# A change to a kernel

A Trainium2 kernel in raw Bass. Each change is traced through the code before it is run; then its result is given, and at the end why.

## The inputs

From the reference program:

~~~python
D_MODEL = 1024
BATCH = 1
SEQ = 128
DEPTH = 2
DEC_BATCH = 1
DEC_SEQ = 512
PAST_LEN = 128
GRID_W = 64
N_EVEN = (DEPTH + 1) // 2
N_ODD = DEPTH // 2
HA = 4
DKA = 128
DVA = 128
CHUNK_A = 64
HB = 4
DKB = 128
DVB = 128
CONV_K = 3
CHUNK_B = 64
HC = 16
KVH = 4
HD = 64
WINDOW = 128
QBLOCK = 128
ROPE_THETA = 10000.0
N_GROUPS = 4
EXPERTS_PER_GROUP = 4
N_EXPERTS = N_GROUPS * EXPERTS_PER_GROUP
TOP_K_IN_GROUP = 2
EXPERT_FF = 256
DN_ALPHA = (2 * DEPTH) ** 0.25
DN_BETA = (8 * DEPTH) ** -0.25
LN_EPS = 1e-5
EVEN_SPLIT_WIDTHS = (HA * DKA, HA * DKA, HA * DVA, HA * DVA, 4 * HA,
                     2 * HB * DKB + HB * DVB, HB * DVB, 2 * HB, 2 * HB)
EVEN_IN = sum(EVEN_SPLIT_WIDTHS)
EVEN_OUT = HA * DVA + HB * DVB
kernel_name = 'bidir_mlstm_deltanet_window_gqa_hmoe_step'
~~~

The reference program's inputs, by name, type and shape:

~~~text
x_prompt: float32 [1, 128, 1024]
x_sample: float32 [1, 512, 1024]
c: float32 [1, 1024]
c_ctx: float32 [1024]
state_mlstm_c: float32 [1, 1, 2, 4, 128, 128]
state_mlstm_n: float32 [1, 1, 2, 4, 128]
state_mlstm_m: float32 [1, 1, 2, 4]
state_delta: float32 [1, 1, 2, 4, 128, 128]
cache_k: float32 [1, 1, 4, 128, 64]
cache_v: float32 [1, 1, 4, 128, 64]
w_mod: float32 [2, 1024, 6144]
b_mod: float32 [2, 6144]
ln_g: float32 [2, 2, 1024]
ln_b: float32 [2, 2, 1024]
w_in_even: float32 [1, 1024, 4128]
mlstm_gate_b: float32 [1, 2, 2, 4]
mlstm_norm_g: float32 [1, 512]
delta_conv_w: float32 [1, 3, 1536]
delta_a_log: float32 [1, 2, 4]
delta_dt_bias: float32 [1, 2, 4]
delta_norm_g: float32 [1, 512]
w_out_even: float32 [1, 1024, 1024]
w_qkv_odd: float32 [1, 1024, 1536]
attn_sink: float32 [1, 16]
w_out_odd: float32 [1, 1024, 1024]
w_grp: float32 [2, 1024, 4]
b_grp: float32 [2, 4]
w_erouter: float32 [2, 4, 1024, 4]
b_erouter: float32 [2, 4, 4]
w_gate: float32 [2, 16, 1024, 256]
w_up: float32 [2, 16, 1024, 256]
w_down: float32 [2, 16, 256, 1024]
~~~

## The kernel

This version passes the check below. Parts that the changes do not touch are left out, as marked.

~~~python
import concourse.bass as bass
from concourse import mybir
from contextlib import ExitStack
import numpy as np
D = 1024
P = 128
KT = D // P
TILES = 5
T = TILES * P
LAT = T - P
HEADS = 4
HW = HEADS * P
DEPTH = 2
EVEN_IN = 4128
NEXP, GRP, EPG, FF = 16, 4, 4, 256
# ... lines 16 to 26 left out
BANKS = 8
PIECES = 4
GROUPS = [(l, q) for l in range(DEPTH) for q in range(3)]
SMALLS = 2456
# ... lines 31 to 36 stand in the diff
    m[C_ID] = p == f
    m[C_FLIP] = p + f == P - 1
# ... lines 39 to 47 left out
def masks():
# ... lines 49 to 51 left out
def iotas():
# ... lines 53 to 77 left out
DURING = ((), ((0, 0), (1, 0)), ((0, 1),), ((1, 1),), ((0, 2),))
def fills(stage, step):
# ... lines 80 to 86 stand in the diff
    piece = plan.get(stage, {}).get(step)
    return [("mod",) + piece] if piece else []
def pieces(stage):
    return [item for step in range(10) for item in fills(stage, step) if item[0] == "mod"]
def unit_fills(stage, step):
    out = []
    for item in fills(stage, step):
        if item[0] == "modT":
            out.append(item)
        elif item[3] == 0:
            out.append(("open",) + item[1:3])
# ... lines 98 to 103 stand in the diff
    out = [(("mod", 0, 0, j), j) for j in range(PIECES - 1)] + [(("in", "gates"), 3), (("mod", 0, 0, PIECES - 1), 3)]
    for n, name in enumerate(("qa", "ka", "va", "oa", "vd", "kd", "qd", "zb")):
# ... lines 106 to 112 stand in the diff
def unit_order():
    u = [("cT",)]
    u += [("convT",)]
    def hT(l, tiles):
        return [("hT", l, t, g) for t in tiles for g in range(2)]
# ... lines 118 to 142 left out
    def router(l):
        out = []
        for t in range(TILES + 1):
            if t < TILES:
                out += [("h2T", l, t, g) for g in range(2)]
            if t:
# ... lines 149 to 156 stand in the diff
    for t in range(TILES):
        u += out_tile(1, t)
    u += router(1)
    return u
def bank_plan(events):
    bank_of, occupant, last, pinned = {}, {}, [None] * BANKS, []
    units, at = [], 0
# ... lines 164 to 169 stand in the diff
            pinned.append(at)
# ... lines 171 to 175 left out
        if e[0] != "mod":
            while at in pinned:
                at = (at + 1) % BANKS
# ... lines 179 to 188 left out
        if e[0] != "mod":
            at = (at + 1) % BANKS
    return units, bank_of, occupant
def build(nc, ins, outs):
# ... lines 193 to 197 left out
    with ctx:
# ... lines 199 to 202 left out
        X = sb("X", [P, TILES, D])
        HT = sb("HT", [P, KT, T])
        SLOTS = sb("SLOTS", [P, NSLOT, SLOT])
        CST = sb("CST", [P, N_CONST, P])
        MB = sb("MB", [P, 3, P], mybir.dt.bfloat16)
        Z = sb("Z", [P, 6 * 2560])
# ... lines 209 to 222 left out
        PS = ctx.enter_context(nc.psum_tensor("PS", [P, BANKS, 512], f32))
        at = [0]
# ... lines 225 to 229 left out
        ident, flip, ones = CST[:, C_ID, :], CST[:, C_FLIP, :], CST[:, C_ONES, :]
        SCR = SLOTS[:, 2, :]
        PRE = Z[:, 12800:15360].rearrange("p (m t) -> p m t", m=4)
        BCF = BC[:, :, :].rearrange("p a b -> p (a b)")
        CN = Z[:, 12800:14864].rearrange("p (s u v) -> p s u v", s=2, u=2 * HEADS)
        SD = BCF[:, 2048:4096].rearrange("p (s u v) -> p s u v", s=2, u=2 * HEADS)
        csil = small(KT * 32)
        MODT = [small(KT * 4).rearrange("p (k j) -> p k j", k=KT) for _ in range(DEPTH)]
# ... lines 238 to 244 stand in the diff
        graw = small(TILES * 32).rearrange("p (t c) -> p t c", t=TILES)
        raw_at = at[0]
# ... lines 247 to 293 left out
        mask_in = SCR[:, 4 * P:7 * P].rearrange("p (n c) -> p n c", n=3)
# ... lines 295 to 376 left out
        NG = routing(1).bitcast(i32)
# ... lines 378 to 381 left out
        IOTA = small(73)
        STACK = IOTA[:, 41:73]
# ... lines 384 to 420 left out
        const_loaded = sem("const_loaded")
        x_loaded = sem("x_loaded")
# ... lines 423 to 425 left out
        unit_done = sem("unit_done")
        unit_out = sem("unit_out")
# ... lines 428 to 461 left out
        gain_loaded = sem("gain_loaded")
# ... lines 463 to 482 left out
        rows_gathered = [[sem(f"rows_gathered{l}_{n}") for n in range(3)] for l in range(DEPTH)]
        xt_done = sem("xt_done")
# ... lines 485 to 515 left out
        for item, slot in weight_loads():
# ... lines 517 to 528 left out
        def last_in_slot(n):
            return max(m for m in range(n) if slot_of(m) == slot_of(n))
# ... lines 531 to 537 stand in the diff
                s = slot_of(load_no[item] + j)
                count[s] += 16 * dmas_of(item)
                arrived_at[load_no[item] + j] = count[s]
        for item in (("in", "gates"), ("mod", 0, 0, PIECES - 1)):
# ... lines 542 to 564 left out
        def slot_cols(n, k, cols):
            item = item_of[n]
            if item == ("mod", 0, 0, 2):
                s = SLOTS[:, 2, 1024:5120]
            elif item == ("in", "gates"):
                s = SLOTS[:, 2, 5120:5376]
            else:
                s = SLOTS[:, slot_of(n), :] if slot_of(n) < NSLOT else Z
            return s[:, 0:k * cols].rearrange("p (k c) -> p k c", k=k)
        w_in = ins["w_in_even"][0].rearrange("(k p) n -> p k n", p=P)
        in_at = {"qa": 0, "ka": 512, "va": 1024, "oa": 1536, "qd": 2064, "kd": 2576, "vd": 3088, "zb": 3600}
# ... lines 576 to 582 stand in the diff
                        sp.wait_ge(ml_done[d], 1)
                    sp.dma_start(outs[2][0, 0].rearrange("d h k v -> k (d h) v"), CN[:, 0, :, 0:P]).then_inc(states_stored, 16)
                    sp.dma_start(outs[3][0, 0].rearrange("d h k -> k (d h)"), CN[:, 0, :, P],
                                 allow_slow_non_contiguous=True).then_inc(states_stored, 16)
                if item == ("wout", 0, 1):
# ... lines 588 to 591 left out
                                 allow_slow_non_contiguous=True).then_inc(states_stored, 16)
                    for d in range(2):
# ... lines 594 to 600 stand in the diff
                        sp.wait_ge(mod_done, pieces_before(*before[1:]) + 1)
                    elif first_moe <= m < first_moe + ETILES:
                        sp.wait_ge(down_done, m - first_moe + 1)
                    else:
                        sp.wait_ge(unit_done, unit_no[last_unit(item_of[m])] + 1)
# ... lines 606 to 608 left out
                if kind == "mod":
                    _, l, q, j = item
# ... lines 611 to 614 left out
                    sp.dma_start(slot_cols(n, 2, 2048), w[:, 2 * j:2 * j + 2, cols]).then_inc(a, 16)
                elif item == ("in", "gates"):
                    dst = slot_cols(n, KT, 32)
                    sp.dma_start(dst[:, :, 0:16], w_in[:, :, 2048:2064]).then_inc(a, 16)
                    sp.dma_start(dst[:, :, 16:32], w_in[:, :, 4112:4128]).then_inc(a, 16)
                elif kind == "in":
                    c = in_at[item[1]]
# ... lines 622 to 628 stand in the diff
                    sp.dma_start(slot_cols(n, KT, 512), w[:, :, c * 512:(c + 1) * 512]).then_inc(a, 16)
                elif kind == "wout":
                    _, l, c = item
                    w = ins["w_out_odd"][0].rearrange("(b s i d) n -> s d b i n", b=2, s=2, i=4)
                    for side in range(2):
                        for b in range(2):
                            sp.dma_start(slot_cols(n, KT, 512)[HD * side:HD * side + HD, 4 * b:4 * b + 4],
# ... lines 636 to 649 left out
            def sync_moe(l):
# ... lines 651 to 654 left out
                if l == 0:
                    sp.wait_ge(unit_done, unit_no[("modT", 1)] + 1)
# ... lines 657 to 667 left out
                for u in range(3):
                    sp.wait_ge(unit_done, unit_no[last_unit(item_of[last_in_slot(n0 + u)])] + 1)
# ... lines 670 to 687 left out
                count_ = sp.value_load(NG[0:1, 0:1], min_val=NEXP, max_val=ETILES)
# ... lines 689 to 697 left out
                with sp.Fori(0, TAIL) as j:
# ... lines 699 to 716 stand in the diff
            for t in range(TILES):
                sp.wait_ge(ln_done, 2 * TILES + t + 1)
                dst = outs[0][0] if t == 0 else outs[1][0, (t - 1) * P:t * P, :]
                sp.dma_start(dst, X[:, t, :]).then_inc(x_stored, 16)
            sp.wait_ge(x_stored, 16 * TILES)
        @block.gpsimd
        def _(pool):
# ... lines 724 to 740 left out
            pool.memset(eps[:, 1:2], 1e-6).then_inc(pool_const, 1)
# ... lines 742 to 748 stand in the diff
            pool.dma_start(CN[:, 1, :, P], ins["state_mlstm_n"][0, 0].rearrange("d h k -> k (d h)"),
                           allow_slow_non_contiguous=True).then_inc(state_loaded, 16)
            pool.dma_start(LNT[:, 0, :], ins["ln_g"][0, 1].rearrange("(k p) -> p k", p=P),
# ... lines 752 to 757 stand in the diff
                for d in range(2):
# ... lines 759 to 765 left out
                    pool.tensor_tensor(heads(mlb(d, 2)), values_one(tile_at(d, s)), col(w, P + 1), ALU.mult)\
# ... lines 767 to 773 stand in the diff
            def first_mask(j, d):
# ... lines 775 to 832 left out
            def pool_moe(l):
# ... lines 834 to 851 left out
                def spread(k, at_, u):
# ... lines 853 to 865 left out
                count_ = pool.value_load(NG[0:1, 0:1], min_val=NEXP, max_val=ETILES)
# ... lines 867 to 902 left out
                pool.wait_ge(rows_spread[l], 16 * count_)
# ... lines 904 to 911 left out
            pool.wait_ge(unit_out, unit_no[("qkv", 2, 0)] + 1)
# ... lines 913 to 924 left out
            residual_tiles(1)
# ... lines 926 to 939 stand in the diff
                return PS[:, bank_of[name], :]
            b = take(("cT",))
            act.activation(csil.rearrange("p (k v r) -> p k v r", k=KT, v=2),
                           b[:, 0:16].rearrange("p (v k) -> p k v", v=2).unsqueeze(3).to_broadcast([P, KT, 2, 16]),
                           ACT.Silu).then_inc(unit_out, 1)
            b = take(("convT",))
            act.activation(convw, b[:, 0:36], ACT.Copy).then_inc(unit_out, 1)
            def mod_out(l, q):
# ... lines 948 to 951 left out
                act.activation(MSUM[:, g % 2, :], b, ACT.Copy).then_inc(unit_out, 1)
                if q:
                    act.wait_ge(unit_out, unit_no[("mod", l, q)] + 1)
                    act.dma_start(mod_dram[l, 4 * q:4 * q + 4].rearrange("g v n -> (g v) n"), MSUM[0:P:16, g % 2, :])\
                        .then_inc(mod_stored, 16)
            def mod_columns(l):
                b = take(("modT", l)).rearrange("p (q m g v r) -> p m g q v r", q=4, m=2, g=2, v=2)
                for m in range(2):
                    i = act.activation(MODT[l][:, :, 2 * m:2 * m + 2].rearrange("p (g q) v -> p g q v", g=2), b[:, m, :, :, :, 0],
                                       ACT.Copy, bias=float(m))
                i.then_inc(unit_out, 1)
            def fill(stage, step):
                for item in fills(stage, step):
                    if item[0] == "modT":
                        mod_columns(item[1])
                    elif item[3] == PIECES - 1:
                        mod_out(*item[1:3])
            def modulate(l, t):
                v = min(t, 1)
                for g in range(2):
                    b = take(("hT", l, t, g))
                    for q in range(4):
                        k = 4 * g + q
                        i = act.activation(HT[:, k, t * P:(t + 1) * P], b[:, q * P:(q + 1) * P], ACT.Identity,
                                           bias=MODT[l][:, k, v:v + 1], scale=MODT[l][:, k, 2 + v:3 + v])
                    i.then_inc(unit_out, 1)
# ... lines 978 to 989 left out
            mod_columns(0)
            act.wait_ge(unit_out, unit_no[("modT", 0)] + 1)
            modulate(0, 0)
            for k in range(KT):
                b = take(("hTlat", k))
                act.activation(HT[:, k, P:T], b, ACT.Identity, bias=MODT[0][:, k, 1:2], scale=MODT[0][:, k, 3:4])\
# ... lines 996 to 1002 stand in the diff
            act.activation(zexp, zabs, ACT.Exp, scale=-1.0).then_inc(act_order, 1)
# ... lines 1004 to 1008 left out
            for d in range(2):
                b = take(("cs", d))
                act.activation(CS[:, 40 * d:40 * d + 40], b[:, 0:40], ACT.Copy).then_inc(unit_out, 1)
            b = take(("ce",))
            act.activation(CE, b[:, 0:80], ACT.Copy).then_inc(unit_out, 1)
            for name, dst in (("rowf", ROWF), ("rowi", ROWI)):
                for d in range(2):
                    for part, (a, e) in enumerate(((0, 512), (512, T))):
                        b = take((name, d, part))
                        act.activation(dst[:, d, a:e], b[0:4, 0:e - a], ACT.Copy).then_inc(unit_out, 1)
            feature_major("ka", KTR, P ** -0.5)
            b = take(("mcol", 0))
            act.activation(MC[:, 0:20], b[:, 0:20], ACT.Copy).then_inc(unit_out, 1)
            b = take(("mcol", 1))
            act.activation(rev, b[:, 0:20], ACT.Copy).then_inc(unit_out, 1)
            b = take(("mflip",))
            act.activation(MC[:, 20:40], b[:, 0:20], ACT.Copy).then_inc(unit_out, 1)
            b = take(("mvb",))
            act.activation(MVB, b[:, 0:56], ACT.Copy).then_inc(unit_out, 1)
            act.wait_ge(arg_ready, 1)
            act.activation(EX[:, :, :], ARG[:, :, :], ACT.Exp).then_inc(exp_ready, 1)
            for t in range(TILES):
                b = take(("tm", "va", t))
                act.activation(values_one(t)[:, :, 0:P], heads(b), ACT.Copy)
                act.activation(values_one(t)[:, :, P], CST[:, C_ONES, 0:HEADS], ACT.Copy).then_inc(unit_out, 1)
                fill("va", t)
            for t in range(TILES):
                b = take(("ktok", "a", t))
                act.activation(KTOK[:, t, :], b, ACT.Copy).then_inc(unit_out, 1)
# ... lines 1038 to 1073 left out
            for t in range(TILES):
                b = take(("vtok", t))
                act.activation(VTOK[:, t, :], b, ACT.Copy).then_inc(unit_out, 1)
# ... lines 1077 to 1080 left out
            for t in range(TILES):
                b = take(("ktok", "d", t))
                act.activation(KTOK[:, t, :], b, ACT.Copy).then_inc(unit_out, 1)
# ... lines 1084 to 1101 left out
            def first_product(j, n, d):
                act.wait_ge(dl_p1[d], 6 * j + n)
                if n < 6:
                    act.activation(P1S[d], by_head(PS[:, 2 * d, :]), ACT.Copy).then_inc(dl_p1s[d], 1)
# ... lines 1106 to 1108 left out
            def inverse_out(j, n, d):
                act.wait_ge(dl_x[d], 6 * j + n + 1)
                act.activation(XT[d, PAIRS[j]], by_head(PS[:, 2 * d + 1, :]), ACT.Copy).then_inc(dl_xs[d], 1)
# ... lines 1112 to 1125 left out
            for t in range(TILES):
                act.wait_ge(ya_done, t + 1)
                act.activation(HT[:, 0:4, t * P:(t + 1) * P], by_head(PS[:, t % 4, :]), ACT.Copy).then_inc(ya_out, 1)
# ... lines 1129 to 1150 left out
            def y_tile(t):
                b = take(("yB", t))
                act.activation(HT[:, 4:8, t * P:(t + 1) * P], by_head(b), ACT.Copy).then_inc(unit_out, 1)
            def out_tile(l, t):
                for n in range(2):
# ... lines 1156 to 1159 left out
                    act.activation(YO[n], b, ACT.Copy).then_inc(unit_out, 1)
# ... lines 1161 to 1166 left out
            def act_moe(l):
                for t in range(TILES + 1):
# ... lines 1169 to 1173 left out
                    if t:
                        b = take(("rtT", l, t - 1))
                        act.activation(RTS[:, (t - 1) % 2, :], b[:, 0:P], ACT.Copy).then_inc(unit_out, 1)
                b = take(("iota", l))
                act.activation(iota_row, b[:, 0:P], ACT.Copy).then_inc(unit_out, 1)
# ... lines 1179 to 1181 left out
                act.activation(RK, b[:, 0:160], ACT.Copy).then_inc(unit_out, 1)
# ... lines 1183 to 1191 left out
                def rows_out(i, u, q):
# ... lines 1193 to 1196 left out
                    act.activation(YE[:, u, 512:1024], PS[:, 6, :], ACT.Copy, scale=WSLOT[:, bass.ds(i, 1)]).then_inc(ye2_ready, 1)
                act.wait_ge(unit_out, unit_no[("tok", l)] + 1)
                act.wait_ge(routed, l + 1)
                count_ = act.value_load(NG[0:1, 0:1], min_val=NEXP, max_val=ETILES)
# ... lines 1201 to 1229 left out
            def scale_rows(l, t):
                act.wait_ge(ln_shift, TILES * l + t + 1)
                act.activation(X[:, t, :], X[:, t, :], ACT.Identity, scale=lnr[:, t:t + 1], bias=lnb[:, t:t + 1])\
                    .then_inc(ln_scaled, 1)
            act_moe(0)
            act.wait_ge(unit_out, unit_no[("modT", 1)] + 1)
            def take_qkv(n, t):
                b = take(("qkv", n, t))
                if n < 2:
                    act.activation(QR[:, t, 512 * n:512 * n + 512], b, ACT.Copy, scale=HD ** -0.5).then_inc(unit_out, 1)
                else:
                    act.activation(KD[:, t, :, :], b[:, 0:256].rearrange("p (g i) -> p g i", g=KVH), ACT.Copy)
                    act.activation(V[:, t, :], b[:, 256:512], ACT.Copy).then_inc(unit_out, 1)
            act.wait_ge(rotated, 1)
# ... lines 1244 to 1252 stand in the diff
                for r in range(2):
                    b = take(("kT", t, r))
                    act.activation(KTT[r][:, :, t * P:(t + 1) * P], b.rearrange("p (g c) -> p g c", g=KVH), ACT.Copy)\
# ... lines 1256 to 1269 left out
            def take_transposed(n):
# ... lines 1271 to 1274 left out
                act.activation(PTB[:, n % 4, 0:w], PS[:, 4 + n % 2, 0:w], ACT.Copy).then_inc(pt_out, 1)
# ... lines 1276 to 1289 left out
            for t in range(TILES):
                scale_rows(1, t)
        @block.vector
        def _(dve):
            count = {}
            def done(i, s=dve_order):
                count[s.name] = count.get(s.name, 0) + 1
# ... lines 1297 to 1303 stand in the diff
            dve.wait_ge(pool_const, 7)
# ... lines 1305 to 1407 left out
            def gated(y, g):
                for t in range(TILES):
                    v = y[:, t, :]
                    done(tt(heads(v), heads(v), col(rstd[:, 4 * t:4 * t + 4], P), ALU.mult))
                    done(tt(v, v, GAIN[:, g, :], ALU.mult))
# ... lines 1413 to 1419 stand in the diff
                    dve.wait_ge(unit_out, unit_no[("fm", name, m, 1)] + 1)
# ... lines 1421 to 1423 left out
                    for a, e in ((0, P), (P, T)):
# ... lines 1425 to 1612 left out
            def dve_moe(l):
                done(dve.tensor_copy(UPIB, CST[:, C_UPI, :]))
                done(dve.tensor_copy(ONESB, ones))
                dve.wait_ge(unit_done, unit_no[("rt", l)] + 1)
# ... lines 1617 to 1652 left out
                dve.wait_ge(unit_out, unit_no[("rank", l)] + 1)
# ... lines 1654 to 1696 left out
                dve.wait_ge(unit_done, unit_no[("tok", l)] + 1)
# ... lines 1698 to 1726 left out
                def hidden(i, u):
                    dve.wait_ge(ht_done, i + (ETILES * l + 1))
                    dve.tensor_copy(HID[:, u], PS[:, 7, 0:256].rearrange("p (m c) -> p m c", m=2)).then_inc(ht_out, 1)
# ... lines 1730 to 1736 left out
                count_ = dve.value_load(NG[0:1, 0:1], min_val=NEXP, max_val=ETILES)
                for i in range(6):
# ... lines 1739 to 1745 left out
                    hidden(i, i % 3)
                    if i < TILES:
                        scaled_residual(i)
                with dve.Fori(2, MAIN) as j:
                    for u in range(3):
                        gated_values(3 * j + u, u)
                        rows_out(3 * j + (u - 1), (u - 1) % 3, j + (u - 1) // 3)
# ... lines 1753 to 1760 stand in the diff
                        u = (NEXP + v) % 3
                        with dve.If(3 * j + (NEXP + v) < count_):
                            gated_values(3 * j + (NEXP + v), u)
                            hidden(3 * j + (NEXP + v), u)
# ... lines 1765 to 1809 left out
            for t in range(1, TILES):
                dve.wait_ge(unit_out, unit_no[("qkv", 2, t)] + 1)
                done(rotate(KD[:, t, :, :], KVH, t), rotated)
            for n in range(2):
                for t in range(TILES):
                    dve.wait_ge(unit_out, unit_no[("qkv", n, t)] + 1)
# ... lines 1816 to 1855 left out
        def _(pe):
            def begin(name):
                if occupant[name] is not None:
                    pe.wait_ge(unit_out, occupant[name] + 1)
                return PS[:, bank_of[name], :]
            def out_of(name):
                pe.wait_ge(unit_out, unit_no[name] + 1)
            def weights(item):
# ... lines 1864 to 1870 stand in the diff
            pe.transpose(b[:, 0:36], convrow, CST[0:36, C_ID, 0:36]).then_inc(unit_done, 1)
            def mod_piece(l, q, j):
                b = begin(("mod", l, q)) if j == 0 else PS[:, bank_of[("mod", l, q)], :]
                n = load_no[("mod", l, q, j)]
                pe.wait_ge(slot_arrived[slot_of(n)], arrived_at[n])
                w = slot_cols(n, 2, 2048)
                if j == 0:
                    for g in range(4):
                        pe.matmul(b[32 * g:32 * g + 32, :], CST[0:4, C_ID, g:g + 1].to_broadcast([4, 32]),
                                  SLOTS[0:4, slot_of(n), 4096:4608], start=True, stop=False)
                last = PIECES - 1
                for k in range(2):
                    for g in range(4):
# ... lines 1884 to 1908 stand in the diff
                    for h in range(2):
                        b = begin(("fm", name, m, h))
                        for k in range(KT):
                            i = pe.matmul(b[:, 0:320], w[:, k, m * P:(m + 1) * P], HT[:, k, 320 * h:320 * h + 320],
                                          start=(k == 0), stop=(k == KT - 1))
                        i.then_inc(unit_done, 1)
                    fill(name, m)
                    if m == 0 and first is not None:
                        first()
            def token_major(name, first=None, before=None):
                w, s = weights(("in", name))
                for t in range(TILES):
# ... lines 1921 to 1926 left out
                    i.then_inc(unit_done, 1)
                    fill(name, t)
                    if t == 0 and first is not None:
                        first()
            def head_transposes(name, src):
                for t in range(TILES):
                    b = begin(name + (t,))
                    for h in range(HEADS):
# ... lines 1935 to 1962 stand in the diff
            for d in range(2):
                b = begin(("cs", d))
                pe.matmul(b[:, 0:40], CST[:, (C_UPI, C_LOI)[d], :], LF[:, 40 * d:40 * d + 40], start=True, stop=True)\
                    .then_inc(unit_done, 1)
            b = begin(("ce",))
            pe.matmul(b[:, 0:80], ones, LF, start=True, stop=True).then_inc(unit_done, 1)
            for name, src, c in (("rowf", v8(LF), 0), ("rowi", raw4, 0)):
                for d in range(2):
                    for part, steps in enumerate((range(4), range(4, 5))):
# ... lines 1972 to 1974 left out
                        i.then_inc(unit_done, 1)
            feature_major("ka")
            for d in range(2):
# ... lines 1978 to 1981 left out
                i.then_inc(unit_done, 1)
            b = begin(("mflip",))
            out_of(("mcol", 1))
            pe.matmul(b[:, 0:20], flip, rev, start=True, stop=True).then_inc(unit_done, 1)
            b = begin(("mvb",))
            pe.wait_ge(mex_ready, 1)
            pe.matmul(b[:, 0:56], CST[0:4, C_ONES, :], MEX[0:4, :], start=True, stop=True).then_inc(unit_done, 1)
# ... lines 1989 to 2039 left out
            def square_sums(name, first):
                for m in range(4):
                    for h in range(2):
                        b = begin(("ssq", name, m, h))
                        pe.wait_ge(sq_ready, first + m + 1)
                        pe.matmul(b[:, 0:320], ones, SQ[:, m, 320 * h:320 * h + 320], start=True, stop=True)\
                            .then_inc(unit_done, 1)
# ... lines 2047 to 2109 left out
            def start_inverse(j, d):
# ... lines 2111 to 2114 left out
                pe.matmul(by_head(b), ident, CM[d][0], start=False, stop=True).then_inc(dl_p2[d], 1)
# ... lines 2116 to 2199 left out
            def y_tile(nth, t):
# ... lines 2201 to 2204 left out
                i.then_inc(unit_done, 1)
            def out_tile(l, t):
                for n in range(2):
                    w, _ = weights(("wout", l, n))
# ... lines 2209 to 2211 left out
                    i.then_inc(unit_done, 1)
                    fill(f"out{l}", 2 * t + n)
            y_tile(0, 0)
            out_of(("yB", 0))
            for t in range(TILES):
                if t + 1 < TILES:
# ... lines 2218 to 2223 stand in the diff
                    out_of(("rtT", l, t))
                    if t == 0:
                        begin(("rt", l))
                    return pe.matmul(scores_at[:, 20 * t:20 * t + 20], RTS[:, t % 2, :], STACK[:, 0:20], start=True, stop=True)
                for t in range(TILES + 1):
                    if t < TILES:
                        pe.wait_ge(h2_ready, TILES * l + t + 1)
                        for g in range(2):
# ... lines 2232 to 2234 left out
                            i.then_inc(unit_done, 1)
                    if t:
# ... lines 2237 to 2239 left out
                        for k in range(KT):
                            g = 32 * (k % 4)
                            i = pe.matmul(b[g:g + 32, 0:P], RW32[k], H2T[:, k, (t - 1) * P:t * P], start=(k < 4), stop=(k >= 4))
                        i.then_inc(unit_done, 1)
                    if t > 1:
                        logits(t - 2)
# ... lines 2246 to 2253 stand in the diff
                    pe.matmul(b[:, 16 * (t + 1):80].rearrange("p (t e) -> p t e", e=16), ONESB,
# ... lines 2255 to 2260 stand in the diff
                i.then_inc(unit_done, 1)
                out_of(("tok", l))
                n0 = load_no[("moe", l)]
# ... lines 2264 to 2281 left out
                def hidden(i, u):
                    pe.wait_ge(hid_ready, i + (ETILES * l + 1))
                    for m in range(2):
                        x = pe.transpose(PS[:, 7, m * P:(m + 1) * P], HIDR[:, u, m * P:(m + 1) * P], ident)
                    x.then_inc(ht_done, 1)
                def down(i, u, first=False):
                    pe.wait_ge(ht_out, i + (ETILES * l + 1))
                    w = SLOTS[:, u, 4096:6144].rearrange("p (k c) -> p k c", k=2)
                    for h in range(2):
                        if not first and not h:
                            pe.wait_ge(ye2_ready, i + ETILES * l)
                        for m in range(2):
# ... lines 2294 to 2299 stand in the diff
                    transposes(i + 1, (i + 1) % 3, (i + 1) // 3)
                    if i:
                        down(i - 1, i - 1, i == 1 and not l)
                    hidden(i, i)
                pe.wait_ge(routed, l + 1)
                count_ = pe.value_load(NG[0:1, 0:1], min_val=NEXP, max_val=ETILES)
# ... lines 2306 to 2317 left out
                with pe.Fori(0, TAIL) as j:
                    for v in range(3):
                        i = 3 * j + (NEXP + v)
                        u = (NEXP + v) % 3
                        with pe.If(i < count_):
                            gate_up(i, u, j + (NEXP + v) // 3)
                            transposes(3 * j + (NEXP + v + 1), (u + 1) % 3, j + (NEXP + v + 1) // 3)
                            hidden(i, u)
                            down(i, u)
                        with pe.Else():
                            pe.wait_ge(xt_done, 3 * j + (NEXP + v + 1 + (ETILES + 1) * l))
                            pe.sem_inc(xt_done, 1)
                            for moved in (gu_done, ht_done, down_done):
# ... lines 2331 to 2338 stand in the diff
                out_of(("hT", 1, t, 1))
                for k in range(KT):
                    i = pe.matmul(b, HT[:, k, t * P:(t + 1) * P], w[:, k, :], start=(k == 0), stop=(k == KT - 1))
                i.then_inc(unit_done, 1)
# ... lines 2343 to 2349 stand in the diff
                    fill(f"qkv{n}", t)
            out_of(("qkv", 2, 0))
            for t in range(TILES + 1):
# ... lines 2353 to 2356 left out
                for r in range(2):
# ... lines 2358 to 2361 left out
                    i.then_inc(unit_done, 1)
            for t in range(TILES):
                for g in range(2):
# ... lines 2365 to 2368 left out
                    i.then_inc(unit_done, 1)
# ... lines 2370 to 2448 left out
    arrays, ins = {}, {}
# ... lines 2450 to 2452 left out
        ins[name] = nc.dram_tensor(f"in_{name}", a.shape, _mybir.dt.from_np(a.dtype), kind="ExternalInput").ap()
# ... lines 2454 to 2458 left out
~~~

## The check

Each version is built for the chip and then run in the instruction-level simulator with its race detector on. The run must end, and the outputs must be finite and agree with the reference within bounds. A version can fail by a data race, a semaphore race, a deadlock, NaN or inf, wrong values, a read of memory that it has not written, or a refusal by the build. The simulator fills memory that was never written with NaN and refuses most reads of bytes that still belong to an earlier tile.

## Change 1, to the kernel above

~~~diff
--- before.py
+++ after.py
@@ -31,6 +31,7 @@
 C_ID, C_FLIP, C_UPI, C_LOI, C_ONES = range(5)
 C_LEV = (5, 12)
 N_CONST = 19
+FIRST_CONST = 5
 def constants():
     p, f = np.meshgrid(np.arange(P), np.arange(P), indexing="ij")
     m = np.zeros((N_CONST, P, P), np.float32)
@@ -80,7 +81,7 @@
     plan = {"qa": {2: (0, 1, 0)}, "ka": {0: (0, 1, 1), 2: (0, 1, 2)}, "va": {2: (0, 1, 3)},
             "oa": {2: (0, 2, 0)}, "vd": {2: (0, 2, 1)}, "kd": {2: (0, 2, 2)}, "qd": {2: (0, 2, 3)},
             "out0": {1: (1, 0, 0), 3: (1, 0, 1), 5: (1, 0, 2), 7: (1, 0, 3)},
-            "qkv2": {0: (1, 1, 0), 2: (1, 1, 1), 4: (1, 1, 2)}, "qkv0": {1: (1, 1, 3), 3: (1, 2, 0)},
+            "join": {0: (1, 1, 0)}, "qkv2": {1: (1, 1, 1), 3: (1, 1, 2)}, "qkv0": {1: (1, 1, 3), 3: (1, 2, 0)},
             "qkv1": {0: (1, 2, 1), 1: (1, 2, 2), 3: (1, 2, 3)}}
     if (stage, step) == ("out0", 8):
         return [("modT", 1)]
@@ -98,6 +99,8 @@
         elif item[3] == PIECES - 1:
             out.append(item[0:3])
     return out
+def rows_ahead(t):
+    return ((0,), (1, 2), (3,), (4,), ())[t]
 def weight_loads():
     def mod(name, slot):
         return [(piece, slot) for piece in pieces(name)]
@@ -106,7 +109,7 @@
         out += [(("in", name), (n + 1) % 2)] + mod(name, n % 2)
     out += [(("wout", 0, 0), 0), (("wout", 0, 1), 1)] + mod("out0", 2)
     out += [(("moe", 0), 0)]
-    out += [(("qkv", 2), 1), (("qkv", 0), 2)] + mod("qkv2", 0) + [(("qkv", 1), 0)] + mod("qkv0", 1) + mod("qkv1", 1)[0:1] + mod("qkv1", 2)[1:]
+    out += mod("join", 0) + [(("qkv", 2), 1)] + mod("qkv2", 0)[0:1] + [(("qkv", 0), 2)] + mod("qkv2", 0)[1:] + [(("qkv", 1), 0)] + mod("qkv0", 1) + mod("qkv1", 1)[0:1] + mod("qkv1", 2)[1:]
     out += [(("wout", 1, 0), 1), (("wout", 1, 1), 2)]
     out += [(("moe", 1), 0)]
     return out
@@ -149,8 +152,9 @@
                 out.append(("rtT", l, t - 1))
         return out + [("iota", l), ("rt", l), ("rank", l), ("tok", l)]
     u += router(0)
+    u += unit_fills("join", 0)
     u += [x for n in (2, 0, 1) for t in range(TILES)
-          for x in (hT(1, range(2) if t == 0 else range(t + 1, min(t + 2, TILES))) if n == 2 else [])
+          for x in (hT(1, rows_ahead(t)) if n == 2 else [])
           + [("qkv", n, t)] + unit_fills(f"qkv{n}", t)]
     u += [("kT", t, r) for t in range(TILES + 1) for r in range(2)]
     u += [("qT", t, g) for t in range(TILES) for g in range(2)]
@@ -164,6 +168,8 @@
     for e in events:
         if e == ("tm", "oa", 0):
             at = 0
+        if e == ("open", 1, 1):
+            at = BANKS - 1
         if e[0] == "h2T" and e[2:] == (0, 0):
             open_bank = ("rt", e[1])
             bank_of[open_bank], occupant[open_bank] = at, last[at]
@@ -238,7 +244,7 @@
         convw = small(36)
         MSUM = SLOTS[:, 0, 5120:6144].rearrange("p (b c) -> p b c", b=2)
         GAIN = SLOTS[:, 1, 4608:5632].rearrange("p (g c) -> p g c", g=2)
-        GATEST = Z[0:32, 7680:7680 + T]
+        GATEST = Z[:, 7680:7680 + T]
         SG = [SLOTS[:, 0, 4608:5120], SLOTS[:, 1, 5632:6144]]
         SQ = SCR[:, 0:2560].rearrange("p (m t) -> p m t", m=4)
         NRM = SCR[:, 2560:5120].rearrange("p (m t) -> p m t", m=4)
@@ -531,7 +537,7 @@
         def dmas_of(item):
             if item == ("in", "gates") or item[0:2] == ("wout", 1):
                 return 2 if item[0] == "in" else 4
-            return 3 if item[0] == "moe" else 2 if item[0] == "mod" and item[3] == 0 else 1
+            return 3 if item[0] == "moe" else 2 if item[0] == "qkv" or item[0] == "mod" and item[3] == 0 else 1
         arrived_at, count = {}, [0] * (NSLOT + 1)
         for item in loads:
             for j in range(ETILES if item[0] == "moe" else 1):
@@ -576,7 +582,7 @@
         block = ctx.enter_context(nc.Block())
         @block.sync
         def _(sp):
-            def load(item):
+            def load(item, halves=range(2)):
                 n = load_no[item]
                 if item == pieces("vd")[0]:
                     for d in range(2):
@@ -594,7 +600,7 @@
                         sp.wait_ge(dl_xs[d], 7 * TILES)
                 elif item == pieces("out0")[0]:
                     sp.wait_ge(yb_var, TILES)
-                elif n > PIECES:
+                elif n > PIECES and 0 in halves:
                     m = last_in_slot(n)
                     before = item_of.get(m)
                     if before and before[0] == "mod" and before[3] < PIECES - 1:
@@ -622,7 +628,9 @@
                     sp.dma_start(slot_cols(n, KT, 512), w_in[:, :, c:c + 512]).then_inc(a, 16)
                 elif kind == "qkv":
                     w = ins["w_qkv_odd"][0].rearrange("(k p) n -> p k n", p=P)
-                    sp.dma_start(slot_cols(n, KT, 512), w[:, :, item[1] * 512:(item[1] + 1) * 512]).then_inc(a, 16)
+                    for h in halves:
+                        k = slice(4 * h, 4 * h + 4)
+                        sp.dma_start(slot_cols(n, KT, 512)[:, k], w[:, k, item[1] * 512:(item[1] + 1) * 512]).then_inc(a, 16)
                 elif kind == "wout" and item[1] == 0:
                     _, l, c = item
                     w = ins["w_out_even"][0].rearrange("(k p) n -> p k n", p=P)
@@ -699,18 +707,21 @@
                     for v in range(3):
                         load_extra(j, v)
                 return count_
-            def load_rows(l, count_):
+            def load_rows(l, count_, behind_two=None):
                 sp.wait_ge(rows_spread[l], 16 * count_)
                 for t in range(TILES):
                     for c in range(2):
                         a = c * T + t * P
                         sp.dma_start(YT[c][:, t, :], yg_dram[a:a + P, :]).then_inc(y_loaded[t], 16)
+                    if t == 1 and behind_two is not None:
+                        behind_two()
             spread = sync_moe(0)
             later = loads[loads.index(("moe", 0)) + 1:-1]
             load(later[0])
-            load_rows(0, spread)
+            load(later[1], (0,))
+            load_rows(0, spread, lambda: load(later[1], (1,)))
             load_router(1)
-            for item in later[1:]:
+            for item in later[2:]:
                 load(item)
             spread = sync_moe(1)
             load_rows(1, spread)
@@ -742,7 +753,7 @@
             pool.memset(lcoef, -1.0).then_inc(pool_const, 1)
             pool.memset(CN[:, 0], 0.0).then_inc(pool_const, 1)
             pool.memset(SD[:, 0], 0.0).then_inc(pool_const, 1)
-            pool.wait_ge(x_loaded, 32)
+            pool.wait_ge(x_loaded, 64)
             pool.wait_ge(unit_done, unit_no[("mod", 0, 0)] + 1)
             pool.dma_start(CN[:, 1, :, 0:P], ins["state_mlstm_c"][0, 0].rearrange("d h k v -> k (d h) v")).then_inc(state_loaded, 16)
             pool.dma_start(SD[:, 1], ins["state_delta"][0, 0].rearrange("d h k v -> k (d h) v")).then_inc(state_loaded, 16)
@@ -752,6 +763,7 @@
                            allow_slow_non_contiguous=True).then_inc(lnt_loaded, 16)
             pool.dma_start(LNT[:, 1, :], ins["ln_b"][0, 1].rearrange("(k p) -> p k", p=P),
                            allow_slow_non_contiguous=True).then_inc(lnt_loaded, 16)
+            pool.dma_start(CST[:, FIRST_CONST:N_CONST, :], ins["consts"][:, FIRST_CONST:N_CONST, :]).then_inc(gain_loaded, 16)
             pool.dma_start(GAIN[:, 0, :], ins["mlstm_norm_g"][0].partition_broadcast(P)).then_inc(gain_loaded, 16)
             pool.dma_start(GAIN[:, 1, :], ins["delta_norm_g"][0].partition_broadcast(P)).then_inc(gain_loaded, 16)
             for s in range(TILES):
@@ -767,7 +779,7 @@
                         .then_inc(ml_vw[d], 1)
             pool.wait_ge(var_ready, 1)
             pool.tensor_tensor(rstd, st20, half, ALU.pow).then_inc(rstd_ready, 1)
-            pool.wait_ge(gain_loaded, 32)
+            pool.wait_ge(gain_loaded, 48)
             for t in range(TILES):
                 pool.wait_ge(unit_out, unit_no[("tm", "zb", t)] + 1)
                 pool.tensor_tensor(ZG[t], ZG[t], by_head(GAIN[:, 1, :]), ALU.mult).then_inc(gate_scaled, 1)
@@ -926,14 +938,14 @@
             pool_moe(1)
         @block.scalar
         def _(act):
-            act.dma_start(CST[:, :, :], ins["consts"]).then_inc(const_loaded, 16)
+            act.dma_start(CST[:, 0:FIRST_CONST, :], ins["consts"][:, 0:FIRST_CONST, :]).then_inc(const_loaded, 16)
             act.dma_start(cin[0:8, :], ins["c_ctx"].rearrange("(k p) -> k p", p=P)).then_inc(const_loaded, 16)
             act.dma_start(cin[8:16, :], ins["c"][0].rearrange("(k p) -> k p", p=P)).then_inc(const_loaded, 16)
             act.dma_start(convrow, ins["delta_conv_w"][0].rearrange("j (m p) -> (j m) p", p=P)).then_inc(const_loaded, 16)
-            act.dma_start(IOTA, ins["iotas"]).then_inc(const_loaded, 16)
-            act.dma_start(mask_in, ins["masks"]).then_inc(const_loaded, 16)
             act.dma_start(X[:, 0, :], ins["x_prompt"][0]).then_inc(x_loaded, 16)
             act.dma_start(X[:, 1:TILES, :], ins["x_sample"][0].rearrange("(t p) n -> p t n", p=P)).then_inc(x_loaded, 16)
+            act.dma_start(IOTA, ins["iotas"]).then_inc(x_loaded, 16)
+            act.dma_start(mask_in, ins["masks"]).then_inc(x_loaded, 16)
             def take(name):
                 n = unit_no[name]
                 act.wait_ge(unit_done, n + 1)
@@ -996,7 +1008,7 @@
                     .then_inc(unit_out, 1)
             for h in range(2):
                 b = take(("gatesT", h))
-                act.activation(GATEST[:, 320 * h:320 * h + 320], b[0:32, 0:320], ACT.Copy).then_inc(unit_out, 1)
+                act.activation(GATEST[:, 320 * h:320 * h + 320], b[:, 0:320], ACT.Copy).then_inc(unit_out, 1)
             b = take(("gates",))
             act.activation(graw, b[:, 0:32 * TILES].rearrange("p (t c) -> p t c", t=TILES), ACT.Copy).then_inc(unit_out, 1)
             act.wait_ge(gate_abs, 1)
@@ -1244,9 +1256,12 @@
             for n in (2, 0, 1):
                 for t in range(TILES):
                     if n == 2:
-                        for a in (range(2) if t == 0 else range(t + 1, min(t + 2, TILES))):
+                        if t == 0:
+                            scale_rows(0, 0)
+                        for a in rows_ahead(t):
+                            modulate(1, a)
+                        for a in rows_ahead(t + 1) if t + 1 < TILES else ():
                             scale_rows(0, a)
-                            modulate(1, a)
                     take_qkv(n, t)
                     fill(f"qkv{n}", t)
             for t in range(TILES + 1):
@@ -1297,7 +1312,7 @@
                 i.then_inc(s, 1)
                 dve.wait_ge(s, count[s.name])
             tt, ts, stt = dve.tensor_tensor, dve.tensor_scalar, dve.scalar_tensor_tensor
-            dve.wait_ge(const_loaded, 96)
+            dve.wait_ge(x_loaded, 64)
             done(dve.tensor_copy(MB[:, :, :], mask_in), masks_ready)
             dve.wait_ge(unit_out, unit_no[("gates",)] + 1)
             dve.wait_ge(small_loaded, 64)
@@ -1413,7 +1428,7 @@
                     dve.wait_ge(unit_out, unit_no[("tm", "oa", t)] + 1)
                     done(tt(v, v, SG[t % 2], ALU.mult), gate_used)
             dve.wait_ge(rstd_ready, 1)
-            dve.wait_ge(gain_loaded, 32)
+            dve.wait_ge(gain_loaded, 48)
             gated(YA, 0)
             def conv(name, dst, g, first):
                 for m in range(4):
@@ -1753,8 +1768,8 @@
                         hidden(3 * j + u, u)
                 i = NEXP - 1
                 gated_values(i, i % 3)
+                hidden(i, i % 3)
                 rows_out(i - 1, (i - 1) % 3, (i - 1) // 3)
-                hidden(i, i % 3)
                 rows_out(i, i % 3, i // 3)
                 with dve.Fori(0, TAIL) as j:
                     for v in range(3):
@@ -1864,7 +1879,7 @@
                 n = load_no[item]
                 pe.wait_ge(slot_arrived[slot_of(n)], arrived_at[n])
                 return slot_cols(n, KT, 32 if item == ("in", "gates") else 512), slot_of(n)
-            pe.wait_ge(const_loaded, 96)
+            pe.wait_ge(const_loaded, 64)
             b = begin(("cT",))
             pe.transpose(b[:, 0:16], cin, CST[0:16, C_ID, 0:16]).then_inc(unit_done, 1)
             b = begin(("convT",))
@@ -1884,25 +1899,27 @@
                         i = pe.matmul(b[32 * g:32 * g + 32, :], csil[:, 32 * (2 * j + k):32 * (2 * j + k) + 32],
                                       w[:, k, 512 * g:512 * g + 512], start=False, stop=(j == last and k == 1))
                 i.then_inc(unit_done if j == last else mod_done, 1)
-            def mod_columns(l):
+            def mod_columns(l, finished=1):
                 g = GROUPS.index((l, 0))
                 b = begin(("modT", l))
                 out_of(("mod", l, 0))
                 for q in range(4):
                     i = pe.transpose(b[:, q * P:(q + 1) * P], MSUM[:, g % 2, q * P:(q + 1) * P], ident)
-                i.then_inc(unit_done, 1)
+                i.then_inc(unit_done, finished)
             def fill(stage, step):
                 for item in fills(stage, step):
                     if item[0] == "modT":
                         mod_columns(item[1])
                     else:
                         mod_piece(*item[1:])
+            def row_transposes(l, t, g):
+                b = begin(("hT", l, t, g))
+                for q in range(4):
+                    i = pe.transpose(b[:, q * P:(q + 1) * P], X[:, t, (4 * g + q) * P:(4 * g + q + 1) * P], ident)
+                return i
             def transposes_of_x(l, t):
                 for g in range(2):
-                    b = begin(("hT", l, t, g))
-                    for q in range(4):
-                        i = pe.transpose(b[:, q * P:(q + 1) * P], X[:, t, (4 * g + q) * P:(4 * g + q + 1) * P], ident)
-                    i.then_inc(unit_done, 1)
+                    row_transposes(l, t, g).then_inc(unit_done, 1)
             def feature_major(name, first=None):
                 w, s = weights(("in", name))
                 for m in range(4):
@@ -1935,28 +1952,37 @@
                         i = pe.transpose(b[:, h * P:(h + 1) * P], src[:, h, t * P:(t + 1) * P], ident)
                     i.then_inc(unit_done, 1)
             out_of(("cT",))
-            for j in range(PIECES):
-                mod_piece(0, 0, j)
-            mod_columns(0)
-            pe.wait_ge(x_loaded, 32)
-            transposes_of_x(0, 0)
-            for k in range(KT):
+            def later_rows(k):
                 b = begin(("hTlat", k))
                 for t in range(1, TILES):
                     i = pe.transpose(b[:, (t - 1) * P:t * P], X[:, t, k * P:(k + 1) * P], ident)
-                i.then_inc(unit_done, 1)
-            out_of(("hTlat", KT - 1))
+                return i
+            for j in range(PIECES - 1):
+                mod_piece(0, 0, j)
+            pe.wait_ge(x_loaded, 64)
+            ahead = 4
+            for g in range(2):
+                row_transposes(0, 0, g)
+            for k in range(ahead):
+                later_rows(k)
+            mod_piece(0, 0, PIECES - 1)
+            mod_columns(0, 1 + 2 + ahead)
+            for k in range(ahead, KT):
+                later_rows(k).then_inc(unit_done, 1)
             w, s = weights(("in", "gates"))
             for h in range(2):
                 b = begin(("gatesT", h))
                 for k in range(KT):
-                    i = pe.matmul(b[0:32, 0:320], w[:, k, :], HT[:, k, 320 * h:320 * h + 320],
-                                  start=(k == 0), stop=(k == KT - 1))
+                    g = k % 4
+                    if h == 0:
+                        out_of(("hTlat", k))
+                    i = pe.matmul(b[32 * g:32 * g + 32, 0:320], w[:, k, :], HT[:, k, 320 * h:320 * h + 320],
+                                  start=(k < 4), stop=(k >= 4))
                 i.then_inc(unit_done, 1)
             b = begin(("gates",))
             out_of(("gatesT", 1))
             for t in range(TILES):
-                i = pe.transpose(b[:, 32 * t:32 * t + 32], GATEST[:, t * P:(t + 1) * P], CST[0:32, C_ID, 0:32])
+                i = pe.matmul(b[:, 32 * t:32 * t + 32], GATEST[:, t * P:(t + 1) * P], STACK, start=True, stop=True)
             i.then_inc(unit_done, 1)
             feature_major("qa")
             pe.wait_ge(gate_lf, 1)
@@ -2218,6 +2244,9 @@
                     y_tile((0, 2, 3, 1, 4)[t + 1], t + 1)
                 out_of(("yB", t))
                 out_tile(0, t)
+            def keep_running(b, n):
+                for _ in range(n):
+                    pe.matmul(b, ones, CST[:, 0:4, :].rearrange("p n c -> p (n c)"), start=True, stop=True)
             def pe_moe(l):
                 scores_at = PS[:, bank_of[("rt", l)], :]
                 def logits(t):
@@ -2246,8 +2275,9 @@
                 b = begin(("iota", l))
                 pe.matmul(b[:, 0:P], IOTA[:, 29:30].to_broadcast([P, P]), ident, start=True, stop=True).then_inc(unit_done, 1)
                 logits(TILES - 1).then_inc(unit_done, 1)
+                b = begin(("rank", l))
+                keep_running(b, 5)
                 pe.wait_ge(chosen, 2 * l + 2)
-                b = begin(("rank", l))
                 pe.matmul(b[:, 0:80], UPIB, HALL, start=True, stop=False)
                 for t in range(TILES - 1):
                     later = TILES - 1 - t
@@ -2255,6 +2285,7 @@
                               HALL[:, 16 * t:16 * t + 16].unsqueeze(1).to_broadcast([P, later, 16]), start=False, stop=False)
                 pe.matmul(b[:, 80:160], ONESB, HALL, start=False, stop=True).then_inc(unit_done, 1)
                 b = begin(("tok", l))
+                keep_running(b, 11)
                 pe.wait_ge(slots_ready, l + 1)
                 for n in range(2 * TILES):
                     i = pe.matmul(b[:, 0:5 * ETILES], HOTL[:, n, :], HOTT[:, n, :, :].rearrange("p v i -> p (v i)"), start=(n == 0), stop=(n == 2 * TILES - 1))
@@ -2294,6 +2325,7 @@
                             x = pe.matmul(PS[:, 5 + h, :], HID[:, u, m, :], w[:, m, 512 * h:512 * h + 512],
                                           start=(m == 0), stop=(m == 1))
                     x.then_inc(down_done, 1)
+                keep_running(PS[:, 0, :], 6)
                 transposes(0, 0, 0)
                 for i in range(3):
                     gate_up(i, i, 0, True)
@@ -2331,8 +2363,10 @@
                                 pe.wait_ge(moved, 3 * j + (NEXP + v + ETILES * l))
                                 pe.sem_inc(moved, 1)
             pe_moe(0)
+            fill("join", 0)
             pe.wait_ge(ye_ready, ETILES)
             pe.wait_ge(ye2_ready, ETILES)
+            keep_running(begin(("hT", 1, 0, 0)), 10)
             def qkv_product(n, t):
                 w, _ = weights(("qkv", n))
                 b = begin(("qkv", n, t))
@@ -2343,7 +2377,7 @@
             for n in (2, 0, 1):
                 for t in range(TILES):
                     if n == 2:
-                        for a in (range(2) if t == 0 else range(t + 1, min(t + 2, TILES))):
+                        for a in rows_ahead(t):
                             pe.wait_ge(ln_scaled, a + 1)
                             transposes_of_x(1, a)
                     qkv_product(n, t)
~~~

### Trace

1. The hunks, in order.
- `FIRST_CONST = 5` splits the CST load.
- Plan: mod piece (1,1,0) moves to a new stage "join"; pieces 1 and 2 go to qkv2 steps 1 and 3.
- `rows_ahead` gives (0), (1,2), (3), (4), ().
- `weight_loads` reorders slots 0, 1, 2 after ("moe", 0). Unit order gains "join".
- `bank_plan` sets `at` to 7 for ("open", 1, 1).
- GATEST grows to 128 partitions.
- qkv loads become two DMAs (`dmas_of` 2, `halves`); `load_rows` gets a callback.
- x_loaded goes 32 to 64, const_loaded 96 to 64, gain_loaded 32 to 48. Pool loads CST planes 5 to 18.
- ACT scales rows ahead of `modulate`.
- DVE runs `hidden(15)` before `rows_out(14)`.
- PE start-up reordered, with one increment of `1 + 2 + ahead`; gatesT is column-tiled and summed through STACK.
- `keep_running` matmuls are added in four places.

2. Load semaphores. const_loaded now receives CST[0:5], two cin and convrow: 4 × 16 = 64, the value in `pe.wait_ge(const_loaded, 64)`. x_loaded receives X twice, IOTA and mask_in: 64, awaited by Pool, DVE and PE. gain_loaded receives CST[5:19] and two GAIN: 48, awaited by Pool and DVE. Every wait is for the full total, which the Trainium skill's DMA page requires before data counts as landed. Does DVE read CST without const_loaded? It next waits on `unit_out` of ("gates",), whose PE chain began after const_loaded 64. Closed for planes 0 to 4.

3. Who reads planes 5 to 18? `C_LEV = (5, 12)` names them. The bodies that use them are left out; `first_mask` on Pool is defined after Pool's wait for 48, and DVE waits for 48 before `gated(YA, 0)` and the later conv and delta work. The named PE reads (C_ID, C_FLIP, C_UPI, C_LOI, C_ONES) are all below 5. No printed read comes earlier.

4. Start-up units on PE. Units here run cT, convT, mod(0,0), modT, hT g0, g1, hTlat 0 to 7; part of that list is left out, but ACT's printed order from modT on fits. By the cycling of `at`, banks are 0, 1, 2, 3, 4, 5, then hTlat0 to 3 at 6, 7, 0, 1. Does work done early wait on something later? hTlat2 waits for the output of cT and hTlat3 for that of convT; ACT takes both before any mod. hTlat4 would land on bank 2, occupied by mod(0,0), and it is issued only after the last piece. So `ahead = 4` is exactly what the ring allows, and there is no cycle.

5. Count. After convT unit_done is 2. The last mod piece makes it 3. `mod_columns(0, 1 + 2 + ahead)` adds 7, making 10: modT, two hT, four hTlat. The remaining four bring 14. Could a reader of hTlat0 pass too early? Its wait is met only by the jump on the last modT transpose, and the TensorE page says matmuls complete in program order. ACT's wait for mod(0,0) at 3 is met by the piece alone. An amount of 7 on a compute increment departs from the skill's short rule "compute semaphores by 1"; whether the builder enforces that is not shown, and no printed line rejects it.

6. The open mod(0,0) accumulation in bank 2 is interrupted by transposes into banks 4, 5, 6, 7, 0, 1. The first_mm zero region is the bank containing the output, so bank 2's bits survive.

7. gatesT. For k = 0 to 3, output partitions 32g take `start=True`, each its own quadrant; k = 4 to 7 accumulate in the same quadrants. Quadrant regions are independent, so no start clears another's bits. All 128 partitions × 320 columns are written before ACT reads `b[:, 0:320]`. HT inputs: `out_of(("hTlat", k))` for each k in h = 0 covers all eight before h = 1, and modulate(0,0) comes earlier in unit_out.

8. GATEST is Z[:, 7680:8320]; the last mod(0,0) weights lie in Z[0:4096] and CN at 12800, so there is no overlap. The product `GATEST.T @ STACK` adds the four quadrant partials if STACK[p, c] is p mod 32 == c. STACK is IOTA[:, 41:73], 32 wide, and its data line is left out; the router already uses its first 20 columns to add four 32-row groups. IOTA has landed through x_loaded 64. The five outputs use disjoint columns with single matmuls, so their starts do no harm.

9. Slot 0 after MoE. `later[0]` is ("mod",1,1,0). It waits on down_done of the last expert tile in slot 0, then issues two DMAs, matching `dmas_of`. (1,1,1) waits mod_done for piece 0, which PE runs at `fill("join", 0)` with no need of SP. (1,1,2) waits for piece 1, at qkv2 step 1; qkv1 then waits for piece 2, at step 3. qkv0 into slot 2 is issued between (1,1,1) and (1,1,2), before its use. Is there a cycle? Each wait is for an earlier PE step whose weights were already issued. None.

10. Halves. `load(later[1], (0,))` performs the down_done wait for slot 1; the second call skips it, but SP has already passed it in order. Each issues one DMA, 32 in all, and PE waits for the total. The callback runs at t = 1 once; layer 1 passes None.

11. Could the join DMA overwrite something live in slot 0, such as YT? The old code issued slot-0 mod loads right after `load_rows` with no wait on YT's readers, so YT in slot 0 would already have raced. MSUM is at 5120 and above; the piece ends at 4608.

12. Join bank 7. Raw hidden outputs use PS[:, 7]. Has DVE read the last? `down(i)` waits `ht_out` at i + 1 for every executed tile, and join follows the last down. Banks 5 and 6, possibly still being read, are not touched until `ye_ready` and `ye2_ready`. The open event pins its bank in code only partly printed, so hT falls on bank 0 next.

13. ACT and PE row order. t = 0: scale 0, modulate 0, scale 1, 2, take qkv(2,0). t = 1: modulate 1, 2, scale 3, take. t = 2: modulate 3, scale 4. t = 3: modulate 4. t = 4: nothing. Takes follow the unit order. PE waits ln_scaled 1, then 2 and 3, 4, 5. New demand: row 2's ln_shift precedes qkv(2,0). Printed DVE and Pool waits on qkv(2,·) stand after the layer's MoE work, so they do not hold it back; the LN body itself is left out.

14. DVE's tail. The loop ends with gated 14, rows_out 13, hidden 14. Then gated 15, hidden 15, rows_out 14, rows_out 15. PE's `down(14)` needs only tile 13's evacuation; `hidden(15)` needs hid_ready 16; `down(15)` needs tile 14's evacuation, after DVE's hidden. Progress holds whether down(14) stands before or after PE's hidden(15).

15. keep_running. `ones` times CST[0:4], 512 fp32 columns, one bank: legal and loaded. In "rank", `begin` precedes the dummies; then `start=True` on [0:80] clears the whole bank's bits, so [80:160] with `start=False` overwrites the junk rather than adding. "tok" starts fresh with n == 0. PS[:, 0] is written after `out_of(("tok", l))`, which is the last unit, so bank 0 has been evacuated. The dummy on hT(1,0,0) follows both ye waits and its own `begin`; `transposes_of_x` overwrites it.

16. Weighing. No fault was established. The riskiest access is join's write to bank 7, closed by `pe.wait_ge(ht_out, ...)` in `down`; next is the increment by 7, closed by TensorE's in-order completion. Residual doubt lies in left-out STACK data, bank pinning and other semaphore users. The forecast is that the version passes.

Verdict before the run: it passes the check (chance of passing: 82 in 100).

### Result

The version passed the check. It also gave the right result on a Trainium2 chip.

## Why change 1 passed

A near version failed with a data race:

~~~text
PsumBankConflict: PSUM bank conflict (core 0): PE WRITE(PS) and the earlier Activation READ(PS) both use PSUM bank 0, partitions 0-31, and nothing orders them: the earlier instruction is Activation instruction #535 and engine PE is only synchronized with Activation instructions through #534.
Prior Instruction I-2884 : ACT Activation wait:S[xt_done]>=R[Activation_tmp_2881] out=[dt.float32@Z_set+5120:[[15360, 128], [1, 512]]] in=[dt.float32@PS_set:[[4096, 128], [1, 512]], 0, 1, 0] func=ActivationFunctionType.Copy 
[cut]
~~~

From that version to this one:

~~~diff
--- before.py
+++ after.py
@@ -2365,7 +2365,7 @@
             pe_moe(0)
             fill("join", 0)
-            keep_running(begin(("hT", 1, 0, 0)), 6)
             pe.wait_ge(ye_ready, ETILES)
             pe.wait_ge(ye2_ready, ETILES)
+            keep_running(begin(("hT", 1, 0, 0)), 10)
             def qkv_product(n, t):
                 w, _ = weights(("qkv", n))
~~~

The weakest place is the filler `keep_running(begin(("hT", 1, 0, 0)), 10)`. It writes a PSUM bank that expert code uses through direct `PS` accesses. `begin` waits only for `occupant[name]`, the previous planned unit, so it does not see those readers.

The near version placed `begin(("hT", 1, 0, 0))` with 6 matmuls before `pe.wait_ge(ye_ready, ETILES)` and `pe.wait_ge(ye2_ready, ETILES)`. Its message names PE's write against an Activation Copy of bank 0 that waits on `xt_done`. That copy is likely the evacuation of a look-ahead transpose. PE was synchronized only through Activation #534; the reader was #535.

This version puts the filler after both waits. The printed `rows_out` on ACT increments `ye2_ready`, and the Trainium skill calls ScalarE's queue strict FIFO. The wait therefore likely covers the earlier copy; ACT's tail is left out. Before the change, `transposes_of_x(1, a)` stood behind the same two waits.

The deciding rule is the message's: two engines on one bank and partitions need an ordering. The skill's PSUM page says the same per bank and 32-partition quadrant, and reports `PSUM_COLLISION` on the chip. No chip run of the near version is shown.

The trace in hindsight. Step 15 decided it: the filler "follows both ye waits and its own `begin`". Step 12 put hT on bank 0, yet named only banks 5 and 6 as possibly still being read; the Activation copy out of bank 0 was missed, and step 16 ranked bank 7 riskiest.

Step 11 is false in "issued slot-0 mod loads right after `load_rows`": `load_router(1)` and the load of `("qkv", 0)` came between, and the new load precedes `load_rows`. YT's placement is left out, so that step rested on a guess.

Step 14's "needs only tile 13's evacuation" leaves out that `down(14)` also waits on `ht_out`. DVE's `hidden(14)` in the loop meets that wait, so the step's conclusion stands.

Steps 3, 8, 12 and 13 also leaned on left-out lines. The pass settles, for the tested inputs, the doubts over STACK's data, the increment of 7 and bank pinning.

To carry over. When filler matmuls are added on a planned PSUM bank, check readers that use the bank outside the plan: the wait inside the plan's own `begin` does not cover them, so the filler must stand behind a wait that does.
